# A change to a kernel

A Trainium2 kernel in Tile for eight cores. Each change is traced through the code before it is run; then its result is given, and at the end why.

## The inputs

From the reference program:

~~~python
D_MODEL = 1024
BATCH = 1
SEQ = 1024
DEPTH = 2
N_MIXERS = 4
GROUP_W = D_MODEL // N_MIXERS
CONV_K = 31
S5_CH = 16
S5_GROUPS = GROUP_W // S5_CH
S5_STATE = 64
SHORT_K = 3
DA_HEADS = 4
DA_VDIM = GROUP_W // DA_HEADS
DA_QKDIM = DA_VDIM // 2
ROT_DIM = DA_QKDIM // 4
ROPE_THETA = 500000.0
Q_BLOCK = 128
FFN_HIDDEN = -(-8 * D_MODEL // (3 * 256)) * 256
IN_CONF = 2 * GROUP_W
IN_S5 = GROUP_W
IN_SC = 3 * GROUP_W
IN_DA = 3 * GROUP_W
OFF_S5 = IN_CONF
OFF_SC = OFF_S5 + IN_S5
OFF_DA = OFF_SC + IN_SC
IN_TOTAL = OFF_DA + IN_DA
DEEPNORM_ALPHA = (2.0 * DEPTH) ** 0.25
DEEPNORM_BETA = (8.0 * DEPTH) ** -0.25
LN_EPS = 1e-5
kernel_name = "hybrid_parallel_mixer_encoder"
~~~

The reference program's inputs, by name, type and shape, before any split over the cores:

~~~text
x: bfloat16 [1, 1024, 1024]
w_in: bfloat16 [2, 1024, 2304]
w_out: bfloat16 [2, 1024, 1024]
conf_dw_w: bfloat16 [2, 31, 256]
conf_dw_b: bfloat16 [2, 256]
conf_ln_g: bfloat16 [2, 256]
conf_ln_b: bfloat16 [2, 256]
s5_a_re: bfloat16 [2, 2, 16, 64]
s5_a_im: bfloat16 [2, 2, 16, 64]
s5_log_step: bfloat16 [2, 2, 16]
s5_b_re: bfloat16 [2, 2, 16, 64, 16]
s5_b_im: bfloat16 [2, 2, 16, 64, 16]
s5_c_re: bfloat16 [2, 2, 16, 16, 64]
s5_c_im: bfloat16 [2, 2, 16, 16, 64]
s5_d: bfloat16 [2, 256]
s5_w_glu: bfloat16 [2, 256, 256]
s5_b_glu: bfloat16 [2, 256]
sc_conv_w: bfloat16 [2, 3, 256]
da_lq1: bfloat16 [2, 32]
da_lk1: bfloat16 [2, 32]
da_lq2: bfloat16 [2, 32]
da_lk2: bfloat16 [2, 32]
da_subln_g: bfloat16 [2, 64]
ln1_g: bfloat16 [2, 1024]
ln1_b: bfloat16 [2, 1024]
w_ffn1: bfloat16 [2, 1024, 2816]
w_ffn3: bfloat16 [2, 1024, 2816]
w_ffn2: bfloat16 [2, 2816, 1024]
ln2_g: bfloat16 [2, 1024]
ln2_b: bfloat16 [2, 1024]
~~~

## The kernel

This version passes the check below. Parts that the changes do not touch are left out, as marked.

~~~python
import math
from contextlib import nullcontext
import ml_dtypes
import numpy as np
import concourse.bass as bass
from concourse import mybir
from concourse.replica_groups import get_cc_xor_peer_info
A = mybir.AluOpType
F = mybir.ActivationFunctionType
X = mybir.AxisListType.X
BF = mybir.dt.bfloat16
F32 = mybir.dt.float32
DEPTH = 2
ALPHA = (2.0 * DEPTH) ** 0.25
EPS = 1e-5
GROUPS = [list(range(8))]
FCH = [(0, 512), (512, 512), (1024, 512), (1536, 512), (2048, 512), (2560, 256)]
C_ID, C_AL, C_PM, C_ON, C_EB, C_J31, C_J3, C_MK, C_END = 0, 128, 256, 384, 512, 752, 799, 830, 846
def input_shard_spec():
    return {}
def _const_table():
    t = np.zeros((128, C_END), np.float32)
# ... lines 23 to 66 left out
def _body(tc, nc, ins, outs, pid, cst_d, rope_d, sb, sb2, ring, psb, pso, psa):
    class Pin:
        def __init__(self, eng):
            self.eng, self.on = eng, False
        def __getattr__(self, nm):
            f = getattr(self.eng, nm)
            def call(*a, **k):
                r = f(*a, **k)
                return tc.keep_in_program_order(r) if self.on and nm != "dma_start" else r
            return call
    V, S, G = Pin(nc.vector), Pin(nc.scalar), nc.gpsimd
    class PE:
        pin = False
        def matmul(self, *a, **k):
            r = nc.tensor.matmul(*a, **k)
            return tc.keep_in_program_order(r) if self.pin else r
        def transpose(self, *a, **k):
            r = nc.tensor.transpose(*a, **k)
            return tc.keep_in_program_order(r) if self.pin else r
    T = PE()
    def bank(shape, dt=F32):
        return psb.tile(shape, dt, name="bank", tag="bank")
    def bank_a(shape, dt=F32):
        return psa.tile(shape, dt, name="acc", tag="acc")
    def bank2(shape, dt=F32):
        return psb.tile(shape, dt, name="st", tag="st")
    wq = []
    def wdma(out, in_):
        d = nc.sync.dma_start(out=out, in_=in_)
        if len(wq) >= 2:
            tc.add_manual_dep(
                d.ins, wq[-2].ins.name,
                mybir.DependencyInfo(mybir.DependencyClass.Sync, mybir.DependencyReason.DATA),
                reason="pace",
            )
        wq.append(d)
    cst = sb.tile([128, C_END], BF, name="cst")
    S.dma_start(out=cst[:], in_=cst_d[:, :])
    xr = sb.tile([128, 1024], BF, name="xr", tag="xh")
# ... lines 106 to 109 left out
    ident = cst[:, C_ID:C_ID + 128]
# ... lines 111 to 114 left out
    def ebig(j):
        return cst[0:16, C_EB + (7 - j) * 16:C_EB + (7 - j) * 16 + 128]
    def load_wi(l):
        wi = sb.tile([128, 8, 2304], BF, name="wi", tag="wi")
        src = ins["w_in"][l].rearrange("(k p) e -> p k e", p=128)
        for c0, c1 in ((1792, 2048), (1536, 1792), (2048, 2304), (0, 256), (256, 512), (512, 768),
                       (768, 1024), (1024, 1280), (1280, 1536)):
            wdma(wi[:, :, c0:c1], src[:, :, c0:c1])
        return wi
    def load_wo(l):
        wg = sb.tile([128, 2, 256], BF, name="wg", tag="wg")
        wdma(wg[:], ins["s5_w_glu"][l].rearrange("(t p) e -> p t e", p=128))
        wo = sb.tile([128, 6, 1024], BF, name="wo", tag="wo")
        src = ins["w_out"][l, 0:768].rearrange("(t p) e -> p t e", p=128)
        for t in (0, 2, 4):
            wdma(wo[:, t:t + 2, :], src[:, t:t + 2, :])
        wod = sb.tile([64, 4, 1024], BF, name="wod", tag="wod")
        wdma(wod[:], ins["w_out"][l, 768:1024].rearrange("(h e) d -> e h d", h=4))
        return wg, wo, wod
    def load_chunk(l, f):
        o, w = FCH[f]
        w1 = ring.tile([128, 8, 512], BF, name="w1", tag="w1")
        w3 = ring.tile([128, 8, 512], BF, name="w3", tag="w3")
        w2 = ring.tile([128, 4, 1024], BF, name="w2", tag="w2")
# ... lines 139 to 149 left out
    rope = sb.tile([128, 256], F32, name="rope")
    S.dma_start(out=rope[:], in_=rope_d[bass.ds(pid, 1)].rearrange("o p c -> (o p) c"))
    an = sb.tile([8, 3, 128], BF, name="an")
    for i, nm in enumerate(("s5_a_re", "s5_a_im")):
        S.dma_start(out=an[:, i, 0:64], in_=ins[nm].rearrange("l d (t g) n -> g (l d t) n", t=2)[bass.ds(pid, 1)].rearrange("o a n -> (o a) n"))
    ls = sb.tile([8, 1], BF, name="ls")
    S.dma_start(out=ls[:], in_=ins["s5_log_step"].rearrange("l d (t g) -> g (l d t)", t=2)[bass.ds(pid, 1)].rearrange("o (a u) -> (o a) u", u=1))
    cn = sb.tile([16, 2, 8, 64], BF, name="cn", tag="r2")
    bn = sb.tile([64, 2, 8, 16], BF, name="bn")
    for i, nm in enumerate(("re", "im")):
        S.dma_start(out=bn[:, i], in_=ins["s5_b_" + nm].rearrange("l d (t g) n p -> g n (l d t) p", t=2)[bass.ds(pid, 1)].rearrange("o n a p -> (o n) a p"))
        S.dma_start(out=cn[:, i],
                    in_=ins["s5_c_" + nm].rearrange("l d (t g) p n -> g p (l d t) n", t=2)[bass.ds(pid, 1)].rearrange("o p a n -> (o p) a n"))
    cw = sb.tile([31, 2, 2, 16], BF, name="cw")
    sw = sb.tile([3, 2, 2, 16], BF, name="sw")
    for l in range(DEPTH):
        G.dma_start(out=cw[:, l], in_=ins["conf_dw_w"][l].rearrange("k (t g p) -> g k t p", t=2, g=8)[bass.ds(pid, 1)].rearrange("o k t p -> (o k) t p"))
        G.dma_start(out=sw[:, l], in_=ins["sc_conv_w"][l].rearrange("k (t g p) -> g k t p", t=2, g=8)[bass.ds(pid, 1)].rearrange("o k t p -> (o k) t p"))
    lq = sb.tile([1, 4, 64], BF, name="lq")
    for i, nm in enumerate(("da_lq1", "da_lq2", "da_lk1", "da_lk2")):
        G.dma_start(out=lq[:, i, :], in_=ins[nm].rearrange("l (o d) -> o (l d)", o=1))
    sd = sb.tile([16, 4], BF, name="sd")
    prow = sb.tile([128, 128], BF, name="prow")
    V.memset(prow[:], 0.0)
    onesf = sb.tile([128, 128], F32, name="onesf")
    V.memset(onesf[:], 1.0)
    ones1 = onesf[0:1, :]
    magic = sb.tile([128, 1], F32, name="magic")
    V.memset(magic[:], 12582912.0)
    nmagic = sb.tile([128, 1], F32, name="nmagic")
    V.memset(nmagic[:], -12582912.0)
    mhalf = sb.tile([128, 4], F32, name="mhalf")
    V.memset(mhalf[:], -0.5)
    vsrc = sb.tile([128, 8, 65], BF, name="vsrc")
    V.memset(vsrc[:], 1.0)
    qkd = sb.tile([128, 8, 192], BF, name="qkd")
    V.memset(qkd[64:128, :, :], 0.0)
    V.memset(qkd[64:65, :, 0:128], 1.0)
    Q = [sb.tile([128, 8, 64], BF, name=f"Q{c}") for c in range(2)]
    V.memset(Q[0][:], 0.0)
    V.memset(Q[1][:], 0.0)
    mt = sb.tile([128, 8, 65], BF, name="mt")
    V.memset(mt[:], 0.0)
    yc = sb.tile([128, 4, 128], BF, name="yc")
    ys = sb.tile([128, 4, 128], BF, name="ys")
    V.memset(yc[:], 0.0)
    V.memset(ys[:], 0.0)
    cio = sb.tile([128, 128], F32, name="cio")
    V.tensor_tensor_scan(cio[:], onesf[:], onesf[:], -1.0, op0=A.mult, op1=A.add)
    def load_small():
        nc.sync.dma_start(out=sd[:], in_=ins["s5_d"].rearrange("l (t g p) -> g p (l t)", t=2, g=8)[bass.ds(pid, 1)].rearrange("o p a -> (o p) a"))
        for i, nm in enumerate(("ln1_g", "ln1_b", "ln2_g", "ln2_b")):
            nc.sync.dma_start(out=prow[16 * i:16 * i + 16, :], in_=ins[nm].rearrange("l (k p) -> (l k) p", p=128))
        for i, nm in enumerate(("conf_dw_b", "conf_ln_g", "conf_ln_b", "s5_b_glu")):
            nc.sync.dma_start(out=prow[64 + 4 * i:68 + 4 * i, :], in_=ins[nm].rearrange("l (k p) -> (l k) p", p=128))
        nc.sync.dma_start(out=prow[80:82, 0:64], in_=ins["da_subln_g"][:, :])
    def transpose8(src, gcol=None, bcol=None):
        pt = bank([128, 8, 128], BF)
        for k in range(8):
            T.transpose(pt[:, k, :], src[:, k * 128:(k + 1) * 128], ident)
        dst = sb2.tile([128, 8, 128], BF, name="xT", tag="xT")
        if gcol is None:
            for h in range(0, 8, 4):
                V.tensor_copy(dst[:, h:h + 4, :], pt[:, h:h + 4, :])
# ... lines 214 to 220 left out
        return dst
    T.pin = V.on = S.on = True
    xT = transpose8(xr)
    def prep_rows(pbank):
        ptp = pbank([128, 128], BF)
        T.transpose(ptp[:], prow[:], ident)
        prt = sb.tile([128, 128], F32, name="prt")
        V.tensor_copy(prt[:], ptp[:])
        hbg = sb.tile([128, 4], F32, name="hbg")
        V.tensor_scalar(hbg[:], prt[:, 76:80], 0.5, None, op0=A.mult)
        subg = sb.tile([64, 2], F32, name="subg")
        for l in range(DEPTH):
            li = 0.8 - 0.6 * math.exp(-0.3 * l)
            V.tensor_scalar(subg[:, l:l + 1], prt[0:64, 80 + l:81 + l], 1.0 - li, None, op0=A.mult)
        return prt, hbg, subg
    def pt_(nm, shape, dt=F32):
        return sb.tile(shape, dt, name=nm, tag=nm)
    def tt(E, o, a, b, op):
        E.tensor_tensor(o, a, b, op=op)
    scratch = {}
    def new_scratch(E, *parts):
        scratch[E] = parts
    def cmul(orr, oi, ar, ai, br, bi, shape, E=None):
        E = E or V
        sz = int(np.prod(shape[1:]))
        def tv(i):
            v = scratch[E][i][:, 0:sz]
            if len(shape) == 3:
                return v.rearrange("p (a b) -> p a b", a=shape[1])
            if len(shape) == 4:
                return v.rearrange("p (a b c) -> p a b c", a=shape[1], b=shape[2])
            return v
        tt(E, tv(0), ar, br, A.mult)
        tt(E, tv(1), ai, bi, A.mult)
        tt(E, orr, tv(0), tv(1), A.subtract)
        tt(E, tv(2), ar, bi, A.mult)
        tt(E, tv(3), ai, br, A.mult)
        tt(E, oi, tv(2), tv(3), A.add)
    MAGIC = 12582912.0
    def reduce_(out, k, x):
        V.tensor_scalar(k, x, 1.0 / (2 * math.pi), MAGIC, op0=A.mult, op1=A.add)
        V.tensor_scalar(k, k, MAGIC, None, op0=A.subtract)
        V.scalar_tensor_tensor(out, k, -6.28125, x, op0=A.mult, op1=A.add)
        V.scalar_tensor_tensor(out, k, -0.0019353071795864769, out, op0=A.mult, op1=A.add)
    class Prep:
        W = 8
        def __init__(self, pf):
            self.pf = pf
            self.ap = pt_("ap", [128, 3, 8])
            self.sc = pt_("sc", [128, 18, 8])
            self.r8 = pt_("r8", [128, 8])
        def mul(self, o, a, b):
            tt(V, o, a, b, A.mult)
        def first(self):
            mul, ap, r8 = self.mul, self.ap, self.r8
            V.tensor_copy(an[:, 0:2, 64:128], an[:, 0:2, 0:64])
            V.tensor_copy(an[:, 2, :], ls[:].broadcast_to([8, 128]))
            pa = self.pf[:, 0:24].rearrange("p (i w) -> p i w", i=3)
            for i in range(3):
                T.matmul(pa[:, i, :], lhsT=an[:, i, :], rhs=ident[0:8, 0:8], start=True, stop=True)
            V.tensor_copy(ap[:], pa)
        def second(self):
            mul, ap, r8 = self.mul, self.ap, self.r8
            step, mag, th, kk, rr = (self.sc[:, i, :] for i in range(5))
            t0 = self.sc[:, 9, :]
            S.activation(step, ap[:, 2, :], F.Exp)
            yield
            mul(t0, ap[:, 0, :], step)
            S.activation(mag, t0, F.Exp)
            mul(th, ap[:, 1, :], step)
            lp = pt_("lp", [1, 2, 64])
            V.tensor_tensor(lp[:], lq[:, 0:2, :], lq[:, 2:4, :], op=A.mult)
            le = pt_("le", [1, 2, 2, 2])
            V.tensor_reduce(le[:, 0], lp[:].rearrange("o i (l d) -> o i l d", l=2), axis=X, op=A.add)
            self.lexp = S.activation(le[:, 1], le[:, 0], F.Exp)
            self.le = le
            reduce_(rr, kk, th)
            V.tensor_scalar(t0, rr, 8.0, None, op0=A.mult)
            reduce_(r8[:], kk, t0)
            V.tensor_scalar(rr, rr, 3.1415925, -3.1415925, op0=A.min, op1=A.max)
        def sines(self):
            rr, sn, sh = (self.sc[:, i, :] for i in range(4, 7))
            S.activation(sn, rr, F.Sin)
            S.activation(sh, rr, F.Sin, scale=0.5)
        def trig(self, l, pool, tag):
            d, r8 = P[l], self.r8
            ct, st = pt_("ct", [128, 4, 128]), pt_("st", [128, 4, 128])
            an_ = pool.tile([128, 4, 128], F32, name=tag, tag=tag)
            d["ct"], d["st"] = ct, st
            for a in range(4):
                if a == 2:
                    yield
                S.activation(st[:, a, :], cio[:], F.Copy, scale=r8[:, 4 * l + a:4 * l + a + 1])
            yield
            V.tensor_scalar(ct[:], st[:], 1.0 / (2 * math.pi), MAGIC, op0=A.mult, op1=A.add)
            V.tensor_scalar(ct[:], ct[:], MAGIC, None, op0=A.subtract)
            V.scalar_tensor_tensor(an_[:], ct[:], -6.28125, st[:], op0=A.mult, op1=A.add)
            V.scalar_tensor_tensor(an_[:], ct[:], -0.0019353071795864769, an_[:], op0=A.mult, op1=A.add)
            V.tensor_scalar(an_[:], an_[:], 3.1415925, -3.1415925, op0=A.min, op1=A.max)
            yield
            S.activation(st[:], an_[:], F.Sin)
            d["sin"] = S.activation(ct[:], an_[:], F.Sin, scale=0.5)
        def cosine(self, l):
            ct = P[l]["ct"]
            S.activation(ct[:], ct[:], F.Square)
            S.activation(ct[:], ct[:], F.Identity, bias=onesf[:, 0:1], scale=-2.0)
        def c_stack(self, pb):
            pcn = pb[0:64, 0:256].rearrange("p (i c) -> p i c", i=2)
            for i in range(2):
                for a in range(8):
                    T.transpose(pcn[:, i, a * 16:a * 16 + 16], cn[:, i, a, :], ident[0:16, 0:16])
            cc = pt_("cc", [128, 2, 8, 16])
            ccf = cc[:].rearrange("p i a q -> p i (a q)")
            S.copy(ccf[0:64], pcn)
            S.mul(ccf[64:128, 0], pcn[:, 1], -1.0)
            S.copy(ccf[64:128, 1], pcn[:, 0])
            self.cc = cc
        def b_stack(self):
            bs = pt_("bs", [128, 2, 8, 16])
            S.copy(bs[0:64], bn[:])
            S.copy(bs[64:128, 0], bn[:, 1])
            S.mul(bs[64:128, 1], bn[:, 0], -1.0)
            self.bs = bs
        def lam(self):
            le = self.le
            lam0 = pt_("lam0", [1, 2])
            for l in range(DEPTH):
                li = 0.8 - 0.6 * math.exp(-0.3 * l)
                V.scalar_tensor_tensor(lam0[:, l:l + 1], le[:, 1, 1, l:l + 1], -li, le[:, 1, 0, l:l + 1], op0=A.add, op1=A.subtract)
            pl = self.pf[:, 24:26]
            T.matmul(pl, lhsT=ones1, rhs=lam0[:], start=True, stop=True)
            nlam = pt_("nlam", [128, 2])
            V.tensor_copy(nlam[:], pl)
            for l in range(DEPTH):
                P[l]["nlam"] = nlam[:, l:l + 1]
        def abar(self):
            mul, ap = self.mul, self.ap
            step, mag, th, kk, rr, sn, sh, cm1, cs = (self.sc[:, i, :] for i in range(9))
            t0, t1, t2, t3, pr, den, fr, fi, mm1 = (self.sc[:, i, :] for i in range(9, 18))
            lr, lim = ap[:, 0, :], ap[:, 1, :]
            mul(t0, lr, lr)
            mul(t1, lim, lim)
            tt(V, den, t0, t1, A.add)
            V.reciprocal(den, den)
            rho8 = pt_("rho8", [128, 8])
            mul(t0, mag, mag)
            mul(t1, t0, t0)
            mul(rho8[:], t1, t1)
            V.tensor_scalar(mm1, mag, -1.0, None, op0=A.add)
            yield
            V.scalar_tensor_tensor(cm1, sh, -2.0, sh, op0=A.mult, op1=A.mult)
            V.tensor_scalar(cs, cm1, 1.0, None, op0=A.add)
            PA = pt_("PA", [128, 2, 9, 8])
            Ar, Ai = PA[:, 0], PA[:, 1]
            V.memset(Ar[:, 0, :], 1.0)
            V.memset(Ai[:, 0, :], 0.0)
            mul(Ar[:, 1, :], mag, cs)
            self.Ar, self.Ai, self.rho8, self.fr, self.fi = Ar, Ai, rho8, fr, fi
            mul(Ai[:, 1, :], mag, sn)
            mul(pr, mag, cm1)
            tt(V, pr, pr, mm1, A.add)
            mul(t0, pr, lr)
            mul(t1, Ai[:, 1, :], lim)
            tt(V, t0, t0, t1, A.add)
            mul(fr, t0, den)
            yield
            mul(t2, Ai[:, 1, :], lr)
            mul(t3, pr, lim)
            tt(V, t2, t2, t3, A.subtract)
            mul(fi, t2, den)
        def powers(self):
            Ar, Ai = self.Ar, self.Ai
            cmul(Ar[:, 2, :], Ai[:, 2, :], Ar[:, 1, :], Ai[:, 1, :], Ar[:, 1, :], Ai[:, 1, :], [128, 8])
            for (o, s_, m, w) in ((3, 1, 2, 2), (5, 1, 4, 4)):
                shp = [128, w, 8]
                cmul(Ar[:, o:o + w, :], Ai[:, o:o + w, :], Ar[:, s_:s_ + w, :], Ai[:, s_:s_ + w, :],
                     Ar[:, m, :].unsqueeze(1).broadcast_to(shp), Ai[:, m, :].unsqueeze(1).broadcast_to(shp), shp)
        def b_bar(self):
            bs = self.bs
            bb = pt_("bb", [128, 2, 8, 16])
            shp = [128, 8, 16]
            cmul(bb[:, 0], bb[:, 1], bs[:, 0], bs[:, 1], self.fr.unsqueeze(2).broadcast_to(shp),
                 self.fi.unsqueeze(2).broadcast_to(shp), shp)
            bbb = pt_("bbb", [128, 8, 16], BF)
            S.copy(bbb[:], bb[:, 0])
            self.bb, self.bbb = bb, bbb
        def conv_a(self, l, pf):
            self.wts = []
            for (w, K, J, n0, o, nm) in ((cw, 31, C_J31, 47, 32, "MC"), (sw, 3, C_J3, 31, 128, "MS")):
                pw = pf[0:16, o:o + 2 * n0].rearrange("p (t n) -> p t n", t=2)
                for t in range(2):
                    T.matmul(pw[:, t, :], lhsT=w[:, l, t, :], rhs=cst[0:K, J:J + n0], start=True, stop=True)
                wts = pt_("wts" + nm, [16, 2, n0], BF)
                S.copy(wts[:], pw)
                self.wts.append(wts)
        def conv_b(self, l, pf):
            for (wts, nb, o, nm) in zip(self.wts, (40, 24), (192, 320), ("MC", "MS")):
                pws = pf[:, o:o + 2 * nb].rearrange("p (t n) -> p t n", t=2)
                for j in range(8):
                    T.matmul(pws, lhsT=ebig(j), rhs=wts[:, :, 7 - j:7 - j + nb], start=j == 0, stop=j == 7)
                wsb = pt_("wsb" + nm, [128, 2 * nb])
                S.copy(wsb[:], pws.rearrange("p t b -> p (t b)"))
                M = pt_(nm, [128, 2, nb, 16], BF)
                tt(G, M[:].rearrange("p t b q -> p (t b) q"), wsb[:].unsqueeze(2).broadcast_to([128, 2 * nb, 16]),
                   mask16.unsqueeze(1).broadcast_to([128, 2 * nb, 16]), A.mult)
                P[l][nm] = M
        def expand(self, l, which, dr, E):
            d = P[l]
            if which == "wt":
                if dr == 0:
                    d["wt"] = sb.tile([128, 2, 4, 8, 16], BF, name="wt", tag="wt")
                dst, src, np_, rdir = d["wt"], self.bb, 8, 0
# ... lines 433 to 446 left out
        def decay(self, l):
            rho = pt_("rho", [128, 4, 128])
            S.copy(rho[:], self.rho8[:, 4 * l:4 * l + 4].unsqueeze(2).broadcast_to([128, 4, 128]))
            V.memset(rho[:, :, 0:1], 0.0)
            P[l]["rho"] = rho
        def vec(self, l, Ew, Ev):
            self.cosine(l)
            self.decay(l)
            for which, E in (("wt", Ew), ("vv", Ev)):
                for dr in range(2):
                    self.expand(l, which, dr, E)
        def mat(self, l, pbank):
            d, bbb = P[l], self.bbb
            vv, wt = d["vv"], d["wt"]
            wri = pt_("wri", [128, 2, 4, 128], BF)
            for i in range(2):
                ptw = pbank([128, 4, 128], BF)
                for a in range(4):
                    T.transpose(ptw[:, a, :], wt[:, i, a].rearrange("p j q -> p (j q)"), ident)
                S.copy(wri[:, i], ptw[:])
            d["wri"] = wri
        def skip(self, l, pbank):
# ... lines 469 to 471 left out
            for t in range(2):
                vf = vv[:, 0, t].rearrange("p s q -> p (s q)")
                vb = vv[:, 0, 2 + t].rearrange("p s q -> p (s q)")
                T.matmul(pk[:, t, 0:128], lhsT=bbb[:, 4 * l + 2 + t, :], rhs=vb[:, 16:144], start=True, stop=False, skip_group_check=True)
                T.matmul(pk[:, t, 112:128], lhsT=bbb[:, 4 * l + t, :], rhs=vf[:, 0:16], start=False, stop=False, skip_group_check=True)
                T.matmul(pk[:, t, 128:240], lhsT=bbb[:, 4 * l + t, :], rhs=vf[:, 16:128], start=False, stop=True, skip_group_check=True)
            sdf = pt_("sdf", [16, 4])
            V.tensor_copy(sdf[:], sd[:])
            S.copy(kall[:], pk[:])
            for t in range(2):
                V.scalar_tensor_tensor(kall[:, t, 112:128], ident[0:16, 0:16], sdf[:, 2 * l + t:2 * l + t + 1], pk[:, t, 112:128],
                                       op0=A.mult, op1=A.add)
            self.kall = kall
        def toep(self, l, pbank):
            kall = self.kall
            pm = pbank([128, 2, 128])
            for j in range(8):
                T.matmul(pm[:], lhsT=ebig(j), rhs=kall[:, :, (7 - j) * 16:(7 - j) * 16 + 128], start=j == 0, stop=j == 7)
            mm = pt_("mm", [128, 2, 128], BF)
            S.copy(mm[:], pm[:])
            P[l]["mm"] = mm
    P = [{}, {}]
    def heat(n, after=None):
        with tc.issue_after(after.ins) if after is not None else nullcontext():
            ph = bank2([128, 512])
            for _ in range(n):
                T.matmul(ph[:], lhsT=ident, rhs=cst[:, 0:512], start=True, stop=True)
    def mm8(out, wi, c0, xT, w=128):
        for k in range(8):
            T.matmul(out, lhsT=wi[:, k, c0:c0 + w], rhs=xT[:, k, :], start=k == 0, stop=k == 7)
    def layernorm(acc):
        st6 = sb2.tile([128, 2, 6], F32, name="st6", tag="st6")
        for i in range(2):
            V.bn_stats(st6[:, i, :], acc[i][:])
        mv = sb2.tile([128, 4], F32, name="mv", tag="mv")
        V.bn_aggr(mv[:, 0:2], st6[:].rearrange("p a b -> p (a b)"))
        V.tensor_scalar(mv[:, 2:3], mv[:, 1:2], EPS, None, op0=A.add)
        G.tensor_tensor(mv[:, 3:4], mv[:, 2:3], mhalf[:, 0:1], op=A.pow)
        V.scalar_tensor_tensor(mv[:, 2:3], mv[:, 0:1], -1.0, mv[:, 3:4], op0=A.mult, op1=A.mult)
        return mv
    def normalize(acc, mv, dst):
        S.activation(dst[:, 0:512], acc[0][:], F.Identity, bias=mv[:, 2:3], scale=mv[:, 3:4])
        V.tensor_scalar(dst[:, 512:1024], acc[1][:], mv[:, 0:1], mv[:, 3:4], op0=A.subtract, op1=A.mult)
    def residual(xT_):
        acc = [psa.tile([128, 512], F32, name="acc", tag="acc") for _ in range(2)]
        for k in range(8):
            T.matmul(acc[k // 4][:, (k % 4) * 128:(k % 4) * 128 + 128], lhsT=xT_[:, k, :], rhs=alphaI,
                     start=k % 4 == 0, stop=False, skip_group_check=True)
        return acc
    class QKV:
        def __init__(self, l, wi, xT):
            self.wi, self.xT = wi, xT
            self.t1 = sb.tile([128, 4, 128], BF, name="t1", tag="sa1")
            self.t2 = sb.tile([128, 4, 128], BF, name="t2", tag="sa2")
            self.qsrc = sb.tile([64, 8, 192], BF, name="qsrc", tag="qsrc")
        def proj(self, h):
            pq = bank([128, 2, 128])
            for i in range(2):
                mm8(pq[:, i, :], self.wi, (1792, 1536)[h] + 128 * i, self.xT)
            hs = slice(2 * h, 2 * h + 2)
            shp = [128, 2, 128]
            V.tensor_tensor(self.t2[:, hs], pq[:], rope[:, 128:256].unsqueeze(1).broadcast_to(shp), op=A.mult)
            V.tensor_tensor(self.t1[:, hs], pq[:], rope[:, 0:128].unsqueeze(1).broadcast_to(shp), op=A.mult)
        def rot(self, h):
            pp = bank([128, 2, 128])
            hs = slice(2 * h, 2 * h + 2)
            T.matmul(pp[:], lhsT=perm, rhs=self.t2[:, hs], start=True, stop=False)
            T.matmul(pp[:], lhsT=ident, rhs=self.t1[:, hs], start=False, stop=True)
            q5 = self.qsrc[:].rearrange("p (t hh hf) c -> p t hh hf c", t=2, hh=2)
            for hh in range(2):
                src = pp[64 * hh:64 * hh + 64]
                if h == 0:
                    dst, src = q5[:, :, hh, :, 0:128], src.unsqueeze(2).broadcast_to([64, 2, 2, 128])
                else:
                    dst, src = q5[:, :, hh, :, 128:192], src.rearrange("p t (f c) -> p t f c", f=2)
                if hh == 0:
                    V.tensor_copy(dst, src)
                else:
                    S.copy(dst, src)
        def val(self):
            pv = bank2([128, 4, 64])
            for k in range(8):
                T.matmul(pv[:], lhsT=self.xT[:, k, :], rhs=self.wi[:, k, 2048:2304], start=k == 0, stop=k == 7)
            v4 = vsrc[:].rearrange("p (h f) c -> p h f c", f=2)
            S.copy(v4[:, :, :, 0:64], pv[:].unsqueeze(2).broadcast_to([128, 4, 2, 64]))
        def send(self):
            vd = sb.tile([128, 8, 65], BF, name="vd", tag="vd")
            with tc.collective(replica_groups=GROUPS, shared_outs=[qkd[0:64], vd[:]], sems=2) as cc:
                s1, s2 = cc.sems
                i1 = cc.remote_dma_broadcast_einops(qkd[0:64], self.qsrc[:], remote_sem=s1, rearrange="R p S c -> S p R c")
                i2 = cc.remote_dma_broadcast_einops(vd[:], vsrc[:], remote_sem=s2, rearrange="R p S c -> S p R c")
                cc.wait_inc(s1, i1, acquire=[qkd[0:64]])
                cc.wait_inc(s2, i2, acquire=[vd[:]])
            return vd
    class Z:
        def __init__(self, l, wi, xT):
            self.l, self.wi, self.xT = l, wi, xT
            self.pb = bank if l == 0 else bank2
            self.zsrc = sb.tile([128, 6, 128], BF, name="zsrc", tag="zsrc")
            self.bgt = sb.tile([128, 2, 128], BF, name="bgt", tag="bgt")
        def glu(self, i):
            if i == 0:
                self.pa = self.pb([128, 4, 128])
            for j in (2 * i, 2 * i + 1):
                mm8(self.pa[:, j, :], self.wi, j * 128, self.xT)
            if i == 1:
                tg = sb.tile([128, 2, 128], F32, name="tg", tag="sa3")
                self.tg = tg
                if self.l:
                    self.gate()
        def gate(self):
            tg = self.tg
            S.activation(tg[:], self.pa[:, 2:4, :], F.Tanh, scale=0.5)
            V.scalar_tensor_tensor(self.zsrc[:, 0:2, :], tg[:], 1.0, self.pa[:, 0:2, :], op0=A.add, op1=A.mult)
        def ub(self, i):
            if i == 0:
                self.pu = bank([128, 4, 128])
            for j in (2 * i, 2 * i + 1):
                mm8(self.pu[:, j, :], self.wi, 512 + j * 128, self.xT)
            S.copy((self.zsrc[:, 2:4, :], self.bgt[:])[i], self.pu[:, 2 * i:2 * i + 2, :])
        def cv(self, i):
            if i == 0:
                self.pc = self.pb([128, 4, 128])
                self.cgs = sb.tile([128, 2, 128], F32, name="cgs", tag="cgs")
            for j in (2 * i, 2 * i + 1):
                mm8(self.pc[:, j, :], self.wi, 1024 + j * 128, self.xT)
            if i == 0:
                self.cp = S.copy(self.cgs[:], self.pc[:, 0:2, :])
            else:
                V.tensor_tensor(self.zsrc[:, 4:6, :], self.cgs[:], self.pc[:, 2:4, :], op=A.mult)
        def send(self):
            zud = sb.tile([128, 6, 128], BF, name="zud", tag="zud")
            with tc.collective(replica_groups=GROUPS, shared_outs=[zud[:]], sems=1) as cc:
                (s3,) = cc.sems
                i3 = cc.remote_dma_broadcast_einops(zud[:], self.zsrc[:], remote_sem=s3, rearrange="R (S p) t c -> S (R p) t c",
                                                    sizes={"p": 16})
                cc.wait_inc(s3, i3, acquire=[zud[:]])
            return zud
    class Attn:
        def __init__(self, l, vd):
            self.l, self.vd = l, vd
            V.tensor_copy(Q[0][0:32], qkd[0:32, :, 128:192])
            S.copy(Q[1][32:64], qkd[32:64, :, 128:192])
            self.qf = [Q[c][:].rearrange("p r c -> p (r c)") for c in range(2)]
            self.nmx = sb.tile([128, 8, 2], F32, name="nmx", tag="nmx")
            self.pT = sb.tile([128, 2304], BF, name="pT", tag="pT")
            self.pos = {}
            self.ysrc = sb.tile([64, 8, 64], BF, name="ysrc", tag="zsrc")
        def sl(self, i):
            return i % 2, slice(i // 2 * 128, i // 2 * 128 + 128)
        def scores(self, i):
            c, qs = self.sl(i)
            for h in range(2):
                pS = psa.tile([128, 4, 128], F32, name="acc", tag="acc")
                T.matmul(pS[:], lhsT=self.qf[c][:, qs], rhs=qkd[:, 4 * h:4 * h + 4, 0:128], start=True, stop=True)
                V.tensor_reduce(self.nmx[:, i, h:h + 1], pS[:].rearrange("p a b -> p (a b)"), axis=X, op=A.max, negate=True)
            V.tensor_tensor(mt[:, i, 64:65], self.nmx[:, i, 0:1], self.nmx[:, i, 1:2], op=A.min)
        def probs(self, i):
            c, qs = self.sl(i)
            if i % 4 == 0:
                pmo = pso.tile([128, 388], F32, name="po", tag="po")
                self.pos[i // 4] = (pmo[:, 0:260].rearrange("p (c q e) -> p c q e", c=2, q=2), pmo[:, 260:388])
            pmx = self.pos[i // 4][1]
            T.matmul(pmx[0:65, :], lhsT=mt[:, i, :], rhs=ident, start=True, stop=True)
            S.copy(self.qf[c][64:65, qs], pmx[64:65, :])
            o = (i % 2) * 1024
            pT = self.pT[:, o:o + 1024].rearrange("p (r q) -> p r q", r=8)
            for g in range(2):
                pST = bank2([128, 4, 128])
                for r in range(4):
                    T.matmul(pST[:, r, :], lhsT=qkd[:, 4 * g + r, 0:128], rhs=self.qf[c][:, qs], start=True, stop=True)
                S.activation(pT[:, 4 * g:4 * g + 4, :], pST[:], F.Exp, scale=32.0 ** -0.5)
        def values(self, i):
            c, qt = i % 2, i // 2
            o = (i % 2) * 1024
            pT = self.pT[:, o:o + 1024].rearrange("p (r q) -> p r q", r=8)
            for r in range(8):
                self.last = T.matmul(self.pos[i // 4][0][:, c, qt % 2, :], lhsT=pT[:, r, :], rhs=self.vd[:, r, :], start=r == 0, stop=r == 7)
        def epilogue(self, h):
            po, l = self.pos[h][0], self.l
            rz = sb.tile([128, 2, 2], F32, name="rz", tag=f"rz{h}")
            V.reciprocal(rz[:], po[:, :, :, 64])
            V.tensor_scalar(rz[:, 1, :], rz[:, 1, :], P[l]["nlam"], None, op0=A.mult)
            oo = sb.tile([128, 2, 2, 64], F32, name="oo", tag=f"sa{h}")
            V.tensor_tensor(oo[:], po[:, :, :, 0:64], rz[:].unsqueeze(3).broadcast_to([128, 2, 2, 64]), op=A.mult)
            V.tensor_tensor(oo[:, 0], oo[:, 0], oo[:, 1], op=A.add)
            ms = sb.tile([128, 2, 2], F32, name="ms", tag=f"ms{h}")
# ... lines 659 to 663 left out
        def scale(self, h):
            on = sb.tile([128, 2, 64], BF, name="on", tag=f"on{h}")
            V.tensor_tensor(on[:], self.oo[:, 0], self.ms[:, 1, :].unsqueeze(2).broadcast_to([128, 2, 64]), op=A.mult)
            self.on = on
        def finish(self, h):
            pto = bank([64, 2, 128], BF)
            for qt in range(2):
                T.transpose(pto[:, qt, :], self.on[:, qt, :], ident)
            V.tensor_scalar(self.ysrc[:, 4 * h:4 * h + 4].rearrange("p a b -> p (a b)"), pto[:].rearrange("p a b -> p (a b)"),
                            subg[:, self.l:self.l + 1], None, op0=A.mult)
    class Chan:
        def __init__(self, l, zud):
            self.d, self.zud = P[l], zud
            self.msrc = sb.tile([128, 6, 128], BF, name="msrc", tag="qsrc")
        def s5_in(self):
            d, zud = self.d, self.zud
            pw1, pw2 = bank([128, 4, 128]), bank([128, 4, 128])
            for i, pw in enumerate((pw1, pw2)):
                for a in range(4):
                    u = zud[:, 2 + a % 2, :]
                    if a >= 2:
                        u = u[:, ::-1]
                    T.matmul(pw[:, a, :], lhsT=d["wri"][:, i, a, :], rhs=u, start=True, stop=True)
            r1 = sb.tile([128, 4, 128], F32, name="r1", tag="wt")
            r2 = sb.tile([128, 4, 128], F32, name="r2", tag="r2")
            V.tensor_tensor(r1[:], pw1[:], d["ct"][:], op=A.mult)
            S.copy(r2[:, 2:4], pw2[:, 2:4])
            for E, src, h in ((G, r2, slice(2, 4)), (V, pw2, slice(0, 2))):
                E.tensor_tensor(r2[:, h], src[:, h], d["st"][:, h], op=A.mult)
                E.tensor_tensor(r1[:, h], r1[:, h], r2[:, h], op=A.add)
            self.r1, self.r2 = r1, r2
        def s5_scan(self):
            d, r1, r2 = self.d, self.r1, self.r2
            for E, h in ((V, slice(0, 2)), (G, slice(2, 4))):
                fl = lambda t: t[:, h].rearrange("p a c -> p (a c)")
                V.tensor_tensor_scan(fl(r2), fl(d["rho"]), fl(r1), 0.0, op0=A.mult, op1=A.add)
                E.tensor_tensor(yc[:, h, 1:128], r2[:, h, 0:127], d["ct"][:, h, 0:127], op=A.mult)
                if E is G:
                    G.tensor_scalar(r2[:, h], r2[:, h], -1.0, None, op0=A.mult)
                    G.tensor_tensor(ys[:, h, 1:128], r2[:, h, 0:127], d["st"][:, h, 0:127], op=A.mult)
                else:
                    V.scalar_tensor_tensor(ys[:, h, 1:128], r2[:, h, 0:127], -1.0, d["st"][:, h, 0:127], op0=A.mult, op1=A.mult)
        def conv(self):
            d, zud, msrc = self.d, self.zud, self.msrc
            pcv = bank([128, 4, 128])
            for (o, M, nd, base) in ((0, d["MC"], 2, 0), (2, d["MS"], 1, 4)):
                for t in range(2):
                    order = [0] + [x for x in range(-nd, nd + 1) if x]
                    for ix, dl in enumerate(order):
                        lo, hi = max(0, -dl), 128 - max(0, dl)
                        s = (nd - dl) * 8
                        T.matmul(pcv[:, o + t, lo:hi], lhsT=M[:, t, s:s + 8, :].rearrange("p b q -> p (b q)"),
# ... lines 716 to 719 left out
        def s5_out(self):
            d, zud, msrc = self.d, self.zud, self.msrc
            py = bank([128, 2, 128])
            for t in range(2):
                T.matmul(py[:, t, :], lhsT=d["mm"][:, t, :], rhs=zud[:, 2 + t, :], start=True, stop=False)
                for a in (t, 2 + t):
                    o = 16 if a < 2 else 0
# ... lines 727 to 732 left out
            y0 = sb.tile([128, 2, 128], F32, name="y0", tag="sa2")
            y1 = sb.tile([128, 2, 128], F32, name="y1", tag="sa3")
            S.activation(y0[:], py[:], F.Square)
            V.scalar_tensor_tensor(y1[:], y0[:], 1.0 / 0.044715, py[:], op0=A.add, op1=A.mult)
            S.activation(y1[:], y1[:], F.Tanh, scale=0.044715 * math.sqrt(2.0 / math.pi))
            V.scalar_tensor_tensor(msrc[:, 2:4, :], y1[:], 1.0, py[:], op0=A.add, op1=A.mult)
        def send(self):
            mdst = sb.tile([128, 6, 128], BF, name="mdst", tag="mdst")
            with tc.collective(replica_groups=GROUPS, shared_outs=[mdst[:]], sems=1) as cc:
                (s1,) = cc.sems
                i1 = cc.remote_dma_broadcast_einops(mdst[:], self.msrc[:], remote_sem=s1,
                                                    rearrange="R (S p) t c -> S (R p) t c", sizes={"p": 16})
                cc.wait_inc(s1, i1, acquire=[mdst[:]])
            return mdst
    class Own:
        def __init__(self, l, mdst, bgt, wog):
            self.l, self.mdst, self.bgt, self.wog = l, mdst, bgt, wog
        def first(self):
            l, mdst = self.l, self.mdst
            wg = self.wog[0]
            zc = sb.tile([128, 2, 128], BF, name="zc", tag="zc")
            for t in range(2):
                V.tensor_scalar(zc[:, t, :], mdst[:, t, :], prt[:, 64 + 2 * l + t:65 + 2 * l + t], None, op0=A.add)
            pmn = bank([128, 128])
            for t in range(2):
# ... lines 758 to 762 left out
            xc = sb.tile([128, 2, 128], F32, name="xc", tag="xc")
            V.tensor_tensor(xc[:], zc[:], pmn[:].unsqueeze(1).broadcast_to([128, 2, 128]), op=A.subtract)
            sq = sb.tile([128, 2, 128], BF, name="sq", tag="sq")
            G.tensor_tensor(sq[:], xc[:], xc[:], op=A.mult)
            ycs = sb.tile([128, 2, 128], BF, name="ycs", tag="ycs")
            G.tensor_tensor(ycs[:], self.bgt[:], mdst[:, 4:6, :], op=A.mult)
            tgl = sb.tile([128, 2, 128], F32, name="tgl", tag="sa2")
# ... lines 770 to 772 left out
        def second(self):
# ... lines 774 to 777 left out
            rs = sb.tile([128, 2], F32, name="rs", tag="rs")
            V.tensor_scalar(rs[:, 0:1], pvr[:], EPS, None, op0=A.add)
            G.tensor_tensor(rs[:, 1:2], rs[:, 0:1], mhalf[:, 0:1], op=A.pow)
            dg = sb.tile([128, 128], F32, name="dg", tag="dg")
            G.tensor_scalar(dg[:], ident, rs[:, 1:2], None, op0=A.mult)
            G.tensor_scalar(tgl[:], tgl[:], 0.25, 0.25, op0=A.mult, op1=A.add)
            ybs = sb.tile([128, 2, 128], BF, name="ybs", tag="ybs")
            G.tensor_tensor(ybs[:], tgl[:], mdst[:, 2:4, :], op=A.mult)
            self.dg, self.ybs = dg, ybs
        def third(self):
            l, xc = self.l, self.xc
            prs = bank([128, 128])
            T.matmul(prs[:], lhsT=onesf[:], rhs=self.dg[:], start=True, stop=True)
            V.tensor_tensor(xc[:], xc[:], prs[:].unsqueeze(1).broadcast_to([128, 2, 128]), op=A.mult)
            ta = sb.tile([128, 2, 128], F32, name="ta", tag="sa3")
# ... lines 793 to 797 left out
            yas = sb.tile([128, 2, 128], BF, name="yas", tag="yas")
            V.tensor_tensor(yas[:], ta[:], xc[:], op=A.mult)
            self.yas = yas
        def project(self, acc, yy, ko):
            for t in range(2):
                for h in range(2):
                    T.matmul(acc[h][:], lhsT=yy[:, t, :], rhs=self.wog[1][:, ko + t, h * 512:h * 512 + 512], start=False, stop=False,
                             skip_group_check=True)
    warm = sb.tile([1, 2], F32, name="warm")
    def preload(func, after):
        with tc.issue_after(after.ins):
            S.activation(warm[:, 1:2], onesf[0:1, 0:1], func)
    chunks = {}
    wog = wi1 = None
    for l in range(DEPTH):
        wi = wi0 if l == 0 else wi1
        T.pin = l == 0
        qk, z = QKV(l, wi, xT), Z(l, wi, xT)
        bgt = z.bgt
        if l == 0:
            pf = pso.tile([128, 512], F32, name="po", tag="po")
            pcb = pso.tile([128, 512], BF, name="po", tag="po")
            cv2 = sb.tile([128, 2, 256], F32, name="cv2", tag="r2")
            new_scratch(V, cv2[:, 0], cv2[:, 1], *(sb.tile([128, 256], F32, name=t, tag=t)[:] for t in ("xc", "yas")))
            new_scratch(G, *(sb2.tile([128, 288], F32, name=t, tag=t)[:] for t in ("sa", "hT") for _ in range(2)))
            prep = Prep(pf)
            qk.proj(0)
            prep.first()
            sec = prep.second()
            next(sec)
            qk.rot(0)
            for _ in sec:
                pass
            qk.proj(1)
            trig = prep.trig(0, sb, "xh")
            next(trig)
            next(trig)
            qk.rot(1)
            prep.sines()
            qk.val()
            vd = qk.send()
            z.glu(0)
            prep.conv_a(0, pf)
            next(trig)
            z.glu(1)
            prep.conv_b(0, pf)
            prep.b_stack()
            ab = prep.abar()
            next(ab)
            next(trig, None)
            at = Attn(l, vd)
            S.activation(warm[:, 1:2], onesf[0:1, 0:1], F.Exp)
            at.scores(0)
            z.ub(0)
            next(ab)
            at.scores(1)
            for _ in ab:
                pass
            at.probs(0)
            z.gate()
            prep.lam()
            prep.c_stack(pcb)
            z.ub(1)
            load_small()
            wog = load_wo(0)
            for f in range(3):
                chunks[0, f] = load_chunk(0, f)
            wi1 = load_wi(1)
            at.scores(2)
            at.probs(1)
            at.values(0)
            z.cv(0)
            prep.powers()
            at.scores(3)
            at.probs(2)
            at.values(1)
            z.cv(1)
            zud = z.send()
            ch = Chan(l, zud)
            prep.b_bar()
            prep.cosine(0)
            prep.expand(0, "vv", 0, G)
            at.scores(4)
            at.probs(3)
            at.values(2)
            prep.expand(0, "wt", 0, V)
            prep.expand(0, "vv", 1, G)
            at.scores(5)
            at.probs(4)
            at.values(3)
            prep.expand(0, "wt", 1, V)
            prep.decay(0)
            ch.conv()
            at.scores(6)
            at.epilogue(0)
            at.probs(5)
            at.values(4)
            prep.mat(0, bank)
            at.scores(7)
            at.scale(0)
# ... lines 898 to 901 left out
            ch.s5_in()
            prep.skip(0, bank)
            at.probs(7)
            at.values(6)
            prep.toep(0, bank)
            ch.s5_scan()
            at.values(7)
# ... lines 909 to 916 left out
        else:
            for h in range(2):
                qk.proj(h)
            qk.rot(0)
            qk.val()
            qk.rot(1)
            vd = qk.send()
            for f in (z.glu, z.ub, z.cv):
                for i in range(2):
                    f(i)
            preload(F.Exp, z.cp)
            zud = z.send()
            fin_t = sb.tile([128, 10, 1024], BF, name="wi", tag="wi")
            for i, nm in enumerate(("ln2_g", "ln2_b")):
                nc.sync.dma_start(out=fin_t[:, 8 + i, :], in_=ins[nm][l].partition_broadcast(128))
            at, ch = Attn(l, vd), Chan(l, zud)
            T.pin = True
            at.scores(0)
            at.scores(1)
# ... lines 936 to 975 left out
        ydst = sb.tile([64, 8, 64], BF, name="ydst", tag="ydst")
# ... lines 977 to 990 left out
        T.pin = False
        heat(6, lm)
        mv = layernorm(acc)
        xh = sb.tile([128, 1024], BF, name="xh", tag="xh")
# ... lines 995 to 998 left out
        def up(f):
# ... lines 1000 to 1007 left out
            sa = sb2.tile([128, 4, 128], BF, name="sa", tag="sa")
            silus.append(S.activation(sa[:, 0:n, :], p1[:, 0:n, :], F.Silu))
            hT = sb2.tile([128, 4, 128], BF, name="hT", tag="hT")
            V.tensor_tensor(hT[:, 0:n, :], sa[:, 0:n, :], p3[:, 0:n, :], op=A.mult)
            return hT
        def down(f, hT):
            o, w = FCH[f]
            w2 = chunks.pop((l, f))[2]
            n = w // 128
            last = f == len(FCH) - 1
            for (h, j) in ([(h, j) for h in range(2) for j in range(n)] if last else
                           [(h, j) for j in range(n) for h in range(2)]):
                lm = T.matmul(acc[h][:], lhsT=hT[:, j, :], rhs=w2[:, j, h * 512:h * 512 + 512], start=False,
                              stop=last and j == n - 1, skip_group_check=True)
            if last and l == 0:
                heat(6, lm)
# ... lines 1024 to 1026 left out
        for f in range(len(FCH)):
# ... lines 1028 to 1036 left out
            if l == 0 and f == 1:
                for c in range(2):
                    V.memset(Q[c][64:65], 0.0)
                ctmp = sb.tile([128, 4, 288], F32, name="ctmp", tag="pT")
# ... lines 1041 to 1052 left out
        if l == 0:
            xh = sb.tile([128, 1024], BF, name="xh", tag="xh")
            normalize(acc, mv, xh)
            xT = transpose8(xh, 32 + l * 8, 48 + l * 8)
        else:
            xf = ring.tile([128, 1024], F32, name="w1", tag="w1")
            fin = sb.tile([128, 1024], BF, name="xh", tag="xh")
# ... lines 1060 to 1084 left out
~~~

## The check

Each version is built for the chip and then run in the instruction-level simulator with its race detector on. The run must end, and the outputs must be finite and agree with the reference within bounds. A version can fail by a data race, a semaphore race, a deadlock, NaN or inf, wrong values, a read of memory that it has not written, or a refusal by the build. The simulator fills memory that was never written with NaN and refuses most reads of bytes that still belong to an earlier tile. Tile gives a tile its slot at its first write; tiles of one tag take their slots in the order in which the code first writes them, while other ready work may be reordered; a deadlock over slots is found when the kernel is built. The race detector takes semaphore waits and drains, with what follows from them, as order. Queue order serves between TensorE's matmuls and transposes, except in the row-tile case below; on another engine it does not order a compute instruction's write after an earlier compute instruction's read, whatever the distance. It also counts as data races, when nothing orders them, two engines on one PSUM bank and 32-partition quadrant, reads included; two matmuls from different row tiles of one tiling mode into one bank and quadrant; and two Pool instructions in which different Q7 cores both read or both write the same 16 partitions, the cores being counted from each operand's start partition. A wait on an engine's compute instruction covers its earlier compute instructions. Most reads of SBUF or PSUM bytes last written under another tensor's name are refused, padding included.

## Change 1, to the kernel above

~~~diff
--- before.py
+++ after.py
@@ -257,11 +257,13 @@
         tt(E, tv(3), ai, br, A.mult)
         tt(E, oi, tv(2), tv(3), A.add)
     MAGIC = 12582912.0
-    def reduce_(out, k, x):
-        V.tensor_scalar(k, x, 1.0 / (2 * math.pi), MAGIC, op0=A.mult, op1=A.add)
-        V.tensor_scalar(k, k, MAGIC, None, op0=A.subtract)
-        V.scalar_tensor_tensor(out, k, -6.28125, x, op0=A.mult, op1=A.add)
-        V.scalar_tensor_tensor(out, k, -0.0019353071795864769, out, op0=A.mult, op1=A.add)
+    def reduce_(out, k, x, tmp):
+        G.tensor_scalar(k, x, 1.0 / (2 * math.pi), MAGIC, op0=A.mult, op1=A.add)
+        G.tensor_scalar(k, k, MAGIC, None, op0=A.subtract)
+        G.tensor_scalar(tmp, k, -6.28125, None, op0=A.mult)
+        G.tensor_scalar(k, k, -0.0019353071795864769, None, op0=A.mult)
+        G.tensor_tensor(out, tmp, x, op=A.add)
+        G.tensor_tensor(out, out, k, op=A.add)
     class Prep:
         W = 8
         def __init__(self, pf):
@@ -294,10 +296,10 @@
             V.tensor_reduce(le[:, 0], lp[:].rearrange("o i (l d) -> o i l d", l=2), axis=X, op=A.add)
             self.lexp = S.activation(le[:, 1], le[:, 0], F.Exp)
             self.le = le
-            reduce_(rr, kk, th)
-            V.tensor_scalar(t0, rr, 8.0, None, op0=A.mult)
-            reduce_(r8[:], kk, t0)
-            V.tensor_scalar(rr, rr, 3.1415925, -3.1415925, op0=A.min, op1=A.max)
+            reduce_(rr, kk, th, self.sc[:, 10, :])
+            G.tensor_scalar(t0, rr, 8.0, None, op0=A.mult)
+            reduce_(r8[:], kk, t0, self.sc[:, 10, :])
+            G.tensor_scalar(rr, rr, 3.1415925, -3.1415925, op0=A.min, op1=A.max)
         def sines(self):
             rr, sn, sh = (self.sc[:, i, :] for i in range(4, 7))
             S.activation(sn, rr, F.Sin)
@@ -325,10 +327,10 @@
             S.activation(ct[:], ct[:], F.Square)
             S.activation(ct[:], ct[:], F.Identity, bias=onesf[:, 0:1], scale=-2.0)
         def c_stack(self, pb):
-            pcn = pb[0:64, 0:256].rearrange("p (i c) -> p i c", i=2)
+            pcn = pb[0:64, 160:416].rearrange("p (i c) -> p i c", i=2)
             for i in range(2):
                 for a in range(8):
-                    T.transpose(pcn[:, i, a * 16:a * 16 + 16], cn[:, i, a, :], ident[0:16, 0:16])
+                    T.matmul(pcn[:, i, a * 16:a * 16 + 16], lhsT=cn[:, i, a, :], rhs=ident[0:16, 0:16], start=True, stop=True)
             cc = pt_("cc", [128, 2, 8, 16])
             ccf = cc[:].rearrange("p i a q -> p i (a q)")
             S.copy(ccf[0:64], pcn)
@@ -406,7 +408,7 @@
             self.bb, self.bbb = bb, bbb
         def conv_a(self, l, pf):
             self.wts = []
-            for (w, K, J, n0, o, nm) in ((cw, 31, C_J31, 47, 32, "MC"), (sw, 3, C_J3, 31, 128, "MS")):
+            for (w, K, J, n0, o, nm) in ((cw, 31, C_J31, 47, 0, "MC"), (sw, 3, C_J3, 31, 94, "MS")):
                 pw = pf[0:16, o:o + 2 * n0].rearrange("p (t n) -> p t n", t=2)
                 for t in range(2):
                     T.matmul(pw[:, t, :], lhsT=w[:, l, t, :], rhs=cst[0:K, J:J + n0], start=True, stop=True)
@@ -414,7 +416,7 @@
                 S.copy(wts[:], pw)
                 self.wts.append(wts)
         def conv_b(self, l, pf):
-            for (wts, nb, o, nm) in zip(self.wts, (40, 24), (192, 320), ("MC", "MS")):
+            for (wts, nb, o, nm) in zip(self.wts, (40, 24), (0, 94), ("MC", "MS")):
                 pws = pf[:, o:o + 2 * nb].rearrange("p (t n) -> p t n", t=2)
                 for j in range(8):
                     T.matmul(pws, lhsT=ebig(j), rhs=wts[:, :, 7 - j:7 - j + nb], start=j == 0, stop=j == 7)
@@ -611,7 +613,7 @@
         def __init__(self, l, vd):
             self.l, self.vd = l, vd
             V.tensor_copy(Q[0][0:32], qkd[0:32, :, 128:192])
-            S.copy(Q[1][32:64], qkd[32:64, :, 128:192])
+            V.tensor_copy(Q[1][32:64], qkd[32:64, :, 128:192])
             self.qf = [Q[c][:].rearrange("p r c -> p (r c)") for c in range(2)]
             self.nmx = sb.tile([128, 8, 2], F32, name="nmx", tag="nmx")
             self.pT = sb.tile([128, 2304], BF, name="pT", tag="pT")
@@ -816,7 +818,7 @@
         bgt = z.bgt
         if l == 0:
             pf = pso.tile([128, 512], F32, name="po", tag="po")
-            pcb = pso.tile([128, 512], BF, name="po", tag="po")
+            pg = pso.tile([128, 512], F32, name="po", tag="po")
             cv2 = sb.tile([128, 2, 256], F32, name="cv2", tag="r2")
             new_scratch(V, cv2[:, 0], cv2[:, 1], *(sb.tile([128, 256], F32, name=t, tag=t)[:] for t in ("xc", "yas")))
             new_scratch(G, *(sb2.tile([128, 288], F32, name=t, tag=t)[:] for t in ("sa", "hT") for _ in range(2)))
@@ -830,33 +832,31 @@
                 pass
             qk.proj(1)
             trig = prep.trig(0, sb, "xh")
+            qk.rot(1)
             next(trig)
             next(trig)
-            qk.rot(1)
-            prep.sines()
             qk.val()
             vd = qk.send()
+            prep.sines()
             z.glu(0)
-            prep.conv_a(0, pf)
+            prep.conv_a(0, pg)
             next(trig)
-            z.glu(1)
-            prep.conv_b(0, pf)
             prep.b_stack()
             ab = prep.abar()
-            next(ab)
             next(trig, None)
             at = Attn(l, vd)
             S.activation(warm[:, 1:2], onesf[0:1, 0:1], F.Exp)
             at.scores(0)
-            z.ub(0)
+            z.glu(1)
             next(ab)
             at.scores(1)
-            for _ in ab:
-                pass
+            prep.lam()
+            next(ab)
+            z.ub(0)
             at.probs(0)
             z.gate()
-            prep.lam()
-            prep.c_stack(pcb)
+            prep.conv_b(0, pg)
+            prep.c_stack(pg)
             z.ub(1)
             load_small()
             wog = load_wo(0)
@@ -866,6 +866,8 @@
             at.scores(2)
             at.probs(1)
             at.values(0)
+            for _ in ab:
+                pass
             z.cv(0)
             prep.powers()
             at.scores(3)
~~~

### Trace

1. The diff, hunk by hunk.
   - `reduce_`: four Vector instructions become six Pool ones, with a new `tmp` operand.
   - `second`: `tmp` is `sc[:, 10, :]`; the times-8 and the clamp go to Pool.
   - `c_stack`: columns 160:416 of its bank, with matmuls replacing transposes.
   - `conv_a`: offsets 0 and 94. `conv_b`: offsets 0 and 94.
   - `Attn.__init__`: the `Q[1]` copy moves from Scalar to Vector.
   - Layer 0: `pcb` (bf16) becomes `pg` (fp32) under tag `po`.
   - Schedule: `qk.rot(1)`, `sines`, `glu(1)`, `ub(0)`, `lam`, `conv_b` and the `abar` segments move.

2. `reduce_` arithmetic. The old form was `out = k*-6.28125 + x`, then `k*-0.0019... + out`. The new form puts the first product in `tmp`, overwrites `k` with the second, adds `x` to `tmp`, then adds `k`. Is `k` overwritten before its first use? No: `G.tensor_scalar(tmp, k, ...)` precedes it. The magic sum is still rounded when stored as fp32, and the next instruction subtracts it. The values agree.

3. Rows of `sc`. In `second` rows 0 to 4 are step, mag, th, kk and rr, and row 9 is `t0`. Row 10 is `t1` in `abar`. Is it live while `reduce_` uses it? `abar` first writes it in `mul(t1, lim, lim)`, on the first `next(ab)`, which is issued after both calls. Tile orders that Vector write after the Pool accesses. `t0` is read by the `mag` Exp before Pool rewrites it; this is a tracked dependency between engines.

4. Pool legality. Every operand is an SBUF fp32 tile of 128 partitions starting at 0; none is PSUM. The Trainium skill's GPSIMD page warns that consecutive Pool instructions are no barrier between cores. Here core k reads and writes its own 16 partitions throughout, and Tile places the semaphores. Mult, add, subtract, min and max are plain elementwise operations.

5. Consumers of the Pool results. `trig` reads `r8` as Scalar's scale operand, and `sines` reads `rr` after the clamp. Both are issued after `for _ in sec`, so the writer precedes the reader. Moving `rot(1)` ahead puts the `qsrc` writes on Scalar ahead of the two `trig` segments, so those writes need none of those Pool results. No cycle appears.

6. Generators. `trig` yields at a = 2, after the loop, and after the clamp. Four `next` calls run copies 0 and 1, copies 2 and 3, the Vector reduction, then the two Sin activations; the fourth ends under a default. `abar` has two yields: segment one after `glu(1)`, segment two after `lam`, and the remainder before `cv(0)`. Does any reader come earlier? `powers` needs `Ar[:,1]` and `Ai[:,1]`, made in segment two; `b_bar` needs `fi`, made in the remainder. Both follow. `sh` and `sn` for segment two come from `sines`, issued much earlier.

7. Slots of `po`. Suppose two slots, the tighter case.
   - Before: first writes were `pf`, `pmo` of `probs(0)`, then `pcb`, which waits for `pf` to end at `lam`.
   - After: `pf` (in `first`), `pg` (in `conv_a`), then `pmo` in `probs(0)`.

   The third tile needs `pf` released. Does anything touch `pf` after `probs(0)`? Its users are `pa` columns 0:24 and `pl = self.pf[:, 24:26]`; the convolutions now use `pg`. `prep.lam()` stands before `at.probs(0)`, and its PE matmul and `nlam` copy need `le` and `lam0`, both earlier in pinned order. So `pf` is freed without a cycle. The next tile, at `probs(4)`, needs `pg`, whose last readers are the `c_stack` copies, before `powers`. Had `lam` stayed in its old place, PE order would have locked; the move closes it.

8. Columns of `pg`. `conv_a` writes 0:94 and 94:156 on 16 partitions, and Scalar copies both into `wts` tiles. `conv_b` then writes 0:80 and 94:142 on 128 partitions, reusing those bytes. Can it overwrite unread weights? The copies are earlier readers of the same tensor, so Tile orders the write after them. `c_stack` takes 160:416, within 512 fp32 columns or 2 KiB.

9. Accumulation in that bank. The PSUM page of the Trainium skill says a first matmul clears the written-bits of the whole bank over its quadrants. Is a group open then? The MC group runs j = 0, a middle j = 4, and j = 7 with stop before MS starts; MS closes before `c_stack`. Each `c_stack` and `conv_a` matmul starts and stops by itself, so cleared bits lose no sum. Data stays. Scalar reads against PE writes in the bank lie within one tensor, which Tile serialises by bank.

10. `c_stack` matmul. `lhsT` is `cn[:, i, a, :]`, [16, 64]; `rhs` is the 16 by 16 identity; the result is [64, 16] in fp32, the transpose. Columns 0:16 for a = 0, 64:80 for a = 4 and 112:128 for a = 7 fill each half for i = 0 and 1, so all 256 columns are written before the three copies. Fp32 output suits a matmul into the fp32 tile. `cn` shares tag `r2` with `cv2`; is `cv2` written first? Its first write is in `powers`, still after `c_stack`.

11. `glu(1)` after `scores(0)`. `pa` holds a `bank` slot from `glu(0)`; `pu` takes another at `ub(0)`; `pc` comes at `cv(0)`. `gate` follows `glu(1)`, which creates `tg`, and releases `pa` before `cv(0)`. Two slots suffice.

12. `Attn`. The Vector copy reads and writes partitions 32 to 63 with one SBUF input; the bytes come from the acquired `qkd`. Vector already waited there for the `Q[0]` copy, so no new cross-core wait arises. The later read by `scores(1)` follows this writer.

13. `conv_b` later: the `MC` and `MS` tiles are set before `ch.conv()`. Lines 898 to 901 and 909 to 916 are left out; the verdict does not rest on them.

14. Weighing. No fault was met. The riskiest new access is the first write of `pmo` in `probs(0)` with `pg` already holding a `po` slot; `prep.lam()` ahead of `at.probs(0)` closes it, as the last use of `pf`. Next is the reuse of `pg` columns 0:156, closed by the `wts` copies and Tile's bank dependencies. The forecast is a pass.

Verdict before the run: it passes the check (chance of passing: 88 in 100).

### Result

The version passed the check.

## Why change 1 passed

A near version deadlocked:

~~~text
concourse.bass_interp.DeadlockException: Deadlock detected!
Tile po_204 (needed by I-473, InstMatmult from kernel.py::84) is waiting for a slot of tag 'po' (without tag= or offset=, a tile's tag is its name) of pool 'pso' (bufs=2); all of that tag's slots are held by po_203, po_432.
Tile wi_555 (needed by I-556, InstDMACopy from kernel.py::95) is waiting for a slot of tag 'wi' (without tag= or offset=, a tile's tag is its name) of pool 'one' (bufs=1); all of that tag's slots are held by wi_123.
If the tiles on a line above must be live at the same time, raise bufs= for their tag or give some of them another tag.
[cut]
~~~

From that version to this one (the hunks that bear on the fault; 3 others are left out):

~~~diff
--- before.py
+++ after.py
@@ -819,5 +819,5 @@
         if l == 0:
             pf = pso.tile([128, 512], F32, name="po", tag="po")
-            pcb = pso.tile([128, 512], BF, name="po", tag="po")
+            pg = pso.tile([128, 512], F32, name="po", tag="po")
             cv2 = sb.tile([128, 2, 256], F32, name="cv2", tag="r2")
             new_scratch(V, cv2[:, 0], cv2[:, 1], *(sb.tile([128, 256], F32, name=t, tag=t)[:] for t in ("xc", "yas")))
@@ -840,5 +840,5 @@
             prep.sines()
             z.glu(0)
-            prep.conv_a(0, pf)
+            prep.conv_a(0, pg)
             next(trig)
             prep.b_stack()
@@ -851,10 +851,11 @@
             next(ab)
             at.scores(1)
+            prep.lam()
             next(ab)
             z.ub(0)
             at.probs(0)
             z.gate()
-            prep.conv_b(0, pf)
-            prep.c_stack(pcb)
+            prep.conv_b(0, pg)
+            prep.c_stack(pg)
             z.ub(1)
             load_small()
@@ -870,5 +871,4 @@
             z.cv(0)
             prep.powers()
-            prep.lam()
             at.scores(3)
             at.probs(2)
~~~

Pool `pso` has two `po` slots, as the near version's message says ("bufs=2"). Tile gives a slot at a tile's first write, so in this version the order is `pf` (in `prep.first()`), `pg` (in `prep.conv_a(0, pg)`), then `pmo` in `at.probs(0)`. That third write needs one of the first two tiles finished. The last use of `pf` is `pl = self.pf[:, 24:26]` in `lam`, and `prep.lam()` stands before `at.probs(0)`; both convolution stages now use `pg`. So `pf` can be released.

In the near version `conv_a`, `conv_b` and `lam` all used `pf`, and `prep.lam()` came after `prep.powers()`. `pmo` could take the second slot in `at.probs(0)`, but `prep.c_stack(pcb)` then first wrote a third tile while `pf` still awaited `lam` and `pmo` still awaited later `values`. With PE pinned to program order, that write stood in front of `lam`'s matmul. The message shows this: the waiter `po_204` is needed by an instruction from line 84, which is `r = nc.tensor.transpose(*a, **k)`, and the only printed transposes into a `po` tile are those of `c_stack`, so it is `pcb`. The holder `po_203`, numbered just before it, is `pf`, created one line earlier, and `po_432` is the `pmo` of `probs(0)`. Its `wi` line is likely a consequence: `load_wi(1)` waits for layer 0's `wi`, still needed by the stalled projections.

On a chip. No chip run of this version is shown, and a pass in the simulator leaves that open.

The trace in hindsight. The forecast was right. Step 7 decided it: it lists the first writes, finds `lam` as the last use of `pf`, and places it before `probs(0)`. Its two slots are confirmed by the near version's message.

Step 7's "`pmo` of `probs(0)`, then `pcb`, which waits for `pf` to end at `lam`" is right: `lam` precedes `c_stack` in the kernel before the change.

Step 10's "Its first write is in `powers`" is right too: `cmul` writes `scratch[V]`, and `powers` is its first caller. 

Step 11 rests on an assumed slot count for `bank`, which is not printed; the pass settles that doubt, and the slot order in step 7, for the build.

To carry over. When pinned code gives a two-slot PSUM tag a third tile, list the tiles by first write and check that the last use of an earlier one is issued before that third first write.
